# A change to a kernel

A Trainium2 kernel in Tile. Each change is traced through the code before it is run; then its result is given, and at the end why.

## The inputs

From the reference program:

~~~python
D_MODEL = 2048
BATCH = 1
SEQ = 512
DEPTH = 1
D_MIX = D_MODEL
HG_DK = 128
HG_DV = 128
HG_WIDTH = D_MIX // 2
HG_HEADS = HG_WIDTH // HG_DV
HG_QK = HG_HEADS * HG_DK
GDN_DK = 128
GDN_DV = 128
GDN_WIDTH = D_MIX - HG_WIDTH
GDN_HEADS = GDN_WIDTH // GDN_DV
GDN_QK = GDN_HEADS * GDN_DK
CONV_K = 4
CHUNK = 64
D_FF = 4 * D_MODEL
N_MOD = 6
EPS = 1e-6
HG_COLS = 2 * HG_QK + 2 * HG_WIDTH
GDN_CONV_CH = 2 * GDN_QK + GDN_WIDTH
GDN_COLS = GDN_CONV_CH + GDN_WIDTH + 2 * GDN_HEADS
IN_COLS = HG_COLS + GDN_COLS
kernel_name = "hybrid_hgrn2_gdn_parallel_heads_adaln"
_drawn_inputs = setup_inputs
def setup_inputs(seed: int = 0) -> dict:
    key = jax.random.key(seed)
    ks = jax.random.split(key, 20)
    f32 = jnp.float32
    nrm = lambda k, s, sc: jax.random.normal(k, s, f32) * sc
    gain = lambda k, s: 1.0 + 0.05 * jax.random.normal(k, s, f32)
    dtv = jnp.exp(jax.random.uniform(ks[13], (DEPTH, GDN_HEADS), f32, np.log(1e-3), np.log(1e-1)))
    return {
        "x": nrm(ks[0], (BATCH, SEQ, D_MODEL), 1.0),
        "c": nrm(ks[1], (BATCH, D_MODEL), 1.0),
        "w_ada": nrm(ks[2], (DEPTH, D_MODEL, N_MOD * D_MODEL), 0.5 * D_MODEL ** -0.5),
        "b_ada": nrm(ks[3], (DEPTH, N_MOD * D_MODEL), 0.02),
        "pre_mix_norm": gain(ks[4], (DEPTH, D_MODEL)),
        "post_mix_norm": gain(ks[5], (DEPTH, D_MODEL)),
        "pre_ffn_norm": gain(ks[6], (DEPTH, D_MODEL)),
        "post_ffn_norm": gain(ks[7], (DEPTH, D_MODEL)),
        "w_in": nrm(ks[8], (DEPTH, D_MODEL, IN_COLS), D_MODEL ** -0.5),
        "hg_lb_logits": nrm(ks[9], (DEPTH + 1, HG_HEADS, HG_DK), 0.5),
        "hg_norm": gain(ks[10], (DEPTH, HG_DV)),
        "gdn_conv_w": nrm(ks[11], (DEPTH, CONV_K, GDN_CONV_CH), CONV_K ** -0.5),
        "gdn_a_log": jnp.log(jax.random.uniform(ks[12], (DEPTH, GDN_HEADS), f32, 1.0, 16.0)),
        "gdn_dt_bias": dtv + jnp.log(-jnp.expm1(-dtv)),
        "gdn_norm": gain(ks[14], (DEPTH, GDN_DV)),
        "w_out": nrm(ks[15], (DEPTH, D_MIX, D_MODEL), D_MIX ** -0.5),
        "w_ff1": nrm(ks[16], (DEPTH, D_MODEL, D_FF), D_MODEL ** -0.5),
        "w_ff2": nrm(ks[17], (DEPTH, D_FF, D_MODEL), D_FF ** -0.5),
    }
def setup_inputs(seed=0):
    import zlib
    import numpy as np
    out = dict(_drawn_inputs(seed))
    spreads = {}
    factors = {'post_mix_norm': 3.543,
     'pre_ffn_norm': 3.63,
     'post_ffn_norm': 3.941,
     'hg_norm': 4.553,
     'gdn_norm': 5.726}
    for name, (base, spread) in spreads.items():
        noise = np.random.default_rng([zlib.crc32(name.encode()), seed]).standard_normal(out[name].shape)
        drawn = base * np.exp(spread * noise) if base else spread * noise
        out[name] = __import__('jax').numpy.asarray(drawn.astype(out[name].dtype))
    for name, factor in factors.items():
        out[name] = (out[name] * factor).astype(out[name].dtype)
    return out
~~~

## The kernel

This version passes the check below. Parts that the changes do not touch are left out, as marked.

~~~python
from contextlib import ExitStack
import concourse.bass as bass
import concourse.tile as tile
from concourse import mybir
from concourse._compat import with_exitstack
from concourse.masks import make_identity
F32 = mybir.dt.float32
F32R = mybir.dt.float32r
I16 = mybir.dt.int16
BF16 = mybir.dt.bfloat16
AF = mybir.ActivationFunctionType
ALU = mybir.AluOpType
P = 128
# ... lines 14 to 21 left out
NLAST = 5
# ... lines 23 to 31 left out
T = 512
D = 2048
KT = D // P
# ... lines 35 to 50 left out
GROUPS = [(0,), (1,)] + [(k, k + 1) for k in range(2, KT, 2)]
# ... lines 52 to 54 left out
def by_tiles(name, a):
    import numpy as np
    if name == "w_ada":
        w = a[0].reshape(P, KT, -1)
        out = []
        for g, j in SLOTS:
            n = len(GROUPS[g]) * P
            nr = 512 // n
            for seg in (1, 0):
                c0 = seg * D + GROUPS[g][0] * P
# ... lines 65 to 87 left out
def steps_of(key, n, k, quarter, ways):
    out = []
    for i in ORDER:
        for t in range(n):
            c, d, e = ((key, q, t) for q in ("11", "22", "12"))
            src = lambda j, q: quarter(q, t) if ways[j] == "dma" else (key, q, t)
            loads, raw, then = {
# ... lines 95 to 109 left out
def ff2_steps(jobs):
    out = []
    for s, (key, k, quarter) in enumerate(jobs):
        after = jobs[s + 1] if s + 1 < len(jobs) else None
        for i in ORDER3 if after is None else ORDER2:
            for t in range(2):
                c, d, e, f = ((key, q, t) for q in ("11", "22", "12", "n"))
                raw = {1: c, 2: (key, "21", t), 6: f, 5: c, 7: e, 3: d, 4: f}[i]
                loads = [(raw, quarter("21", t))] if i == 2 else []
                then = {1: [("dma", c, quarter("12", t))], 6: [("dma", f, quarter("21", t))]}.get(i, [])
                if after is not None and (i, t) in ((5, 1), (4, 0)):
                    l2, s2 = first_sums(after[0], 1 if i == 4 else 0, after[2])
                    loads, then = loads + l2, then + s2
                if s == 0 and (i, t) == (1, 0):
                    l2, s2 = first_sums(key, 1, quarter)
# ... lines 125 to 127 left out
class WeightStream:
    def __init__(self, nc, pool, plan, load_ahead, split_ahead, bufs):
        self.nc, self.pool, self.plan = nc, pool, plan
        self.la, self.sa, self.bufs = load_ahead, split_ahead, bufs
        self.on_get = None
        self.on_load = None
        self.alt = None
        self.pool_l = ()
        self.nl = self.ns = self.ng = 0
        self.raw, self.hl = {}, {}
# ... lines 138 to 148 left out
        self.held = {}
        self.nt = 0
        self.slots = None
        self.spare = []
        self.pairs = [None]
    def _tag(self):
        key = self.loads[self.nl][0]
# ... lines 156 to 171 left out
    def _load(self):
        key, ap = self.loads[self.nl]
        e = self._tag()
        assert e is not None, key
        tag, pool, nb = e
        i = self.nt
        self.nt += 1
        self.held.setdefault(tag, []).append((key, i))
        if hasattr(pool, "tile"):
            raw = pool.tile([P, 1024], F32, tag=tag, name=f"raw{i}", bufs=nb)
        else:
            raw = pool
        self.nc.sync.dma_start(out=raw, in_=ap)
        self.raw[key] = raw
# ... lines 186 to 188 left out
    def _pair(self, i):
        kind = self.pairs.pop(0)
        self.pairs.append(kind)
        if kind is None:
            return (self.pool.tile([P, 1024], F32R, tag="wh", name=f"wh{i}", bufs=self.bufs[1]),
                    self.pool.tile([P, 1024], F32R, tag="wl", name=f"wl{i}", bufs=self.bufs[2]))
        if kind == "2":
            return (self.wide.tile([P, 1024], F32R, tag="wh2", name=f"wh{i}", bufs=1),
                    self.wide.tile([P, 1024], F32R, tag="wl2", name=f"wl{i}", bufs=1))
        w = self.wide.tile([P, 2048], F32R, tag=kind, name=f"w{i}", bufs=1)
        return w[:, :1024], w[:, 1024:]
    def _split(self):
        i = self.ns
        while self.nl < self.upto[i]:
            self._load()
        e = self.plan[i]
        step = e[1][0] == "step"
        key = e[3] if step else i
        raw = self.raw[key]
        self.uses[key] -= 1
        if not step and len(e) > 2:
            if isinstance(self.alt, list):
                h, lo = self.alt.pop(0)
            else:
                h, lo = (self.alt.tile([P, 1024], F32R, tag=t, name=f"{t}{i}", bufs=e[2]) for t in ("wh", "wl"))
        else:
# ... lines 215 to 221 stand in the diff
            lo.rearrange("p (k n) -> p k n", k=k),
        )
        self.ns += 1
        if step:
            for how, out, *src in e[4]:
                if out not in self.raw:
                    self.raw[out] = self.spare.pop(0)
                    self.spare.append(self.raw[out])
                o = self.raw[out]
                if how == "dma":
                    self.uses[out] -= 1
                    self.nc.gpsimd.dma_start(out=o, in_=src[0], accum_op=ALU.add)
                else:
                    for k_ in [out] + src:
                        self.uses[k_] -= 1
                    eng = self.nc.gpsimd if how == "pool" else self.nc.vector
                    eng.tensor_tensor(out=o, in0=self.raw[src[-1]], in1=self.raw[src[0]], op=ALU.add)
    def get(self, key):
        i = self.ng
        assert self.plan[i][0] == key, (self.plan[i][0], key)
        n = len(self.plan)
        st = min(n, i + 1 + (len(self.pairs) - 1 if len(self.pairs) > 1 else self.sa))
        if len(self.pairs) > 1:
            while self.ns < st:
                self._split()
            while self.nl < len(self.loads) and self._free():
                self._load()
        else:
            while self.nl < min(len(self.loads), self.upto[i] + self.la) and isinstance(self.loads[self.nl][0], int):
                self._load()
                while self.ns < min(self.nl, st):
                    self._split()
            while self.ns < st:
                self._split()
        self.ng += 1
        if self.on_get is not None:
            self.on_get()
        return self.hl.pop(i)
# ... lines 260 to 267 left out
):
    nc = tc.nc
    PSUM = bass.MemoryType.PSUM
    xf = x[0]
    outf = out[0]
    Wi = w_in[: KT * NH * P * 1024].rearrange("(i p n) -> i p n", p=P, n=1024)
    Wab = w_in[KT * NH * P * 1024 :].rearrange("(p n) -> p n", p=P)
    const = ctx.enter_context(tc.tile_pool(name="const", bufs=1))
    big = ctx.enter_context(tc.tile_pool(name="big", bufs=1))
    wpool = ctx.enter_context(tc.tile_pool(name="wpool", bufs=2))
    dram = ctx.enter_context(tc.tile_pool(name="dram", bufs=1, space=bass.MemoryType.DRAM))
    def wrow(W, r, nb):
        return W[r // 256 * 4 + nb], 2
    start_blocks, start_units = START_BLOCKS, START_UNITS
    NB_FF = DFF // P
    RB = 4
    NR = NB_FF // RB
    plan = []
    for i, (k0, nk, bls) in enumerate(start_units):
        plan.append((("in", i), (Wi[i], 8)))
    for i, col in enumerate(IN1_COLS):
# ... lines 289 to 294 stand in the diff
            for nb in nbs:
                e = (("out", r, nb), wrow(w_out, r * P, nb))
                other = (nb == 3 and i >= 8 - NLAST) or (nb == 0 and len(nbs) == 2 and i > 0)
                plan.append(e + (NLAST,) if other else e)
# ... lines 299 to 305 stand in the diff
        return lambda q, t: wrow(w_ff2, rs[t] * RB * P + (int(q[0]) - 1) * 256, m + 2 * (int(q[1]) - 1))[0]
    CHUNKS = [(0, NR - 1)] + [(r, r + 1) for r in range(1, NR - 1, 2)]
    for r in range(1, NR):
        plan += steps_of(("f1", r), 2, 8, f1_quarter(r), WAYS1)
    jobs = [(("s2", c_, m), 2, f2_quarter(rs, m)) for c_, rs in enumerate(CHUNKS) for m in range(2)]
    l2, s2 = first_sums(jobs[0][0], 0, jobs[0][2])
    e = plan[-2]
    plan[-2] = e[:2] + (e[2] + l2, e[3], e[4] + s2)
    plan += ff2_steps(jobs)
    psx = ctx.enter_context(tc.tile_pool(name="psx", bufs=1, space=PSUM))
    def bank(tag, name):
        return psx.tile([P, T], F32, tag=tag, name=name, bufs={"pj": PJ, "wg": 5 - PJ}.get(tag, 1))
    clock = [0.0]
    def mm(ps, lhsT, rhs, start=True, stop=True, cost=None, chain=False):
        nc.tensor.matmul(ps, lhsT=lhsT, rhs=rhs, start=start, stop=stop, skip_group_check=chain)
# ... lines 321 to 328 left out
    def tp(ps, in_):
        nc.tensor.transpose(out=ps, in_=in_, identity=ident)
        clock[0] += 0.107
    ws = WeightStream(nc, wpool, plan, 3, 1, (3, 2, 2, 3))
    ws.start()
    ident = const.tile([P, P], F32, name="ident")
    make_identity(nc, ident)
    ones = const.tile([P, P], F32, name="ones")
    nc.gpsimd.memset(ones, 1.0)
    onesr = const.tile([P, P], F32R, name="onesr")
    nc.gpsimd.tensor_copy(out=onesr, in_=ones)
# ... lines 340 to 381 left out
    hH = big.tile([P, KT, T], F32R, tag="hH", name="hH")
    hL = big.tile([P, KT, T], F32R, tag="hL", name="hL")
# ... lines 384 to 388 left out
    sc1f = const.tile([P, KT], F32, name="sc1f")
    shf = const.tile([P, KT], F32, name="shf")
# ... lines 391 to 431 left out
    def column_sum(ps, i, a, w, start=True, stop=True, cost=0.08, chain=False):
# ... lines 433 to 441 left out
    def mm3(ps, aH, aL, bH, bL, start, stop, chain=False):
        mm(ps, aH, bH, start, False, chain=chain)
        mm(ps, aH, bL, False, False, chain=chain)
        mm(ps, aL, bH, False, stop, chain=chain)
    partst = ExitStack()
    part_pool = partst.enter_context(tc.tile_pool(name="part", bufs=1))
# ... lines 448 to 453 left out
    def mt(tag, name, bufs=1, shape=(P, T), dt=F32):
# ... lines 455 to 460 left out
        nc.scalar.copy(out=up[:, 3:], in_=u)
# ... lines 462 to 513 left out
    sp = startst.enter_context(tc.tile_pool(name="start", bufs=1))
# ... lines 515 to 523 left out
    oT = big.tile([P, 16, T], F32, tag="y", name="xo")
# ... lines 525 to 546 left out
        nc.scalar.copy(out=convT, in_=pv[:, :96])
    pv = sm("pv")
    nc.tensor.transpose(out=pv[:, :114], in_=vec, identity=ident[:114, :114])
    nc.scalar.copy(out=vecT, in_=pv[:, :114])
# ... lines 551 to 571 left out
    junk = sp.tile([P, 1024], BF16, name="junkx")
    rstd = sp.tile([P, 4], F32, name="rstdx")
    stage = sp.tile([P, 4, T], F32, name="stage")
# ... lines 575 to 577 left out
    def x_thread():
        yield "xload", 0
        early[0] = bank("sg", "pt0")
        pr = bank("sh", "prx")
        def spread(tok, dg):
            ts = slice(tok * P, (tok + 1) * P)
            mm(pr[:, ts], ones, dg)
            nc.vector.tensor_copy(out=R1[:, ts], in_=pr[:, ts])
        for tok in range(4):
            for hf in range(2):
# ... lines 588 to 590 left out
                nc.scalar.activation(out=junk, in_=xn4[:, tok, hf * 1024 : (hf + 1) * 1024], func=AF.Square,
                                     accum_out=ssx2[:, hf, tok : tok + 1])
# ... lines 593 to 597 left out
            dg = sp.tile([P, P], F32, tag="dgx", bufs=2, name=f"dgx{tok}")
# ... lines 599 to 614 left out
            partial[bl] = part_pool.tile([P, T], F32, tag="part", bufs=6, name=f"part{nm}")
# ... lines 616 to 667 left out
        for kt in range(KT):
# ... lines 669 to 671 left out
        nc.scalar.copy(out=abT, in_=pab[:32, :])
# ... lines 673 to 793 left out
        for tok in range(4):
# ... lines 795 to 883 left out
    def halves(ps, lhsT, rhs, gs=(0, 1)):
# ... lines 885 to 893 left out
        ps = pj(f"pj{col}")
        for hf in range(2):
# ... lines 896 to 901 left out
    def finish_head(name, slot, osb, sso, nw, gate, rq=None):
        rs = mt("rs" + name[0], f"rs{name}", 1, (P, NCH))
# ... lines 904 to 925 left out
        junk = mt("junk", f"junk{h}", 1, (P, P), BF16)
# ... lines 927 to 932 left out
        kt = mt("kt", f"kt{h}", 2, (P, NCH, P))
# ... lines 934 to 947 left out
        rs = mt("ya", f"rsm{h}", 1, (P, NCH, P))
# ... lines 949 to 996 left out
    def gdn_rec(h):
# ... lines 998 to 1001 left out
        junk = mt("junkq", f"junkq{h}", 1, (P, P), BF16)
# ... lines 1003 to 1014 left out
        at = mt("at", f"at{h}", 1, (P, NCH, P))
# ... lines 1016 to 1037 left out
        for l, extra in ((4, values), (5, queries)):
            py = pw(f"py{h}_{l}")
            halves(py, lambda s, ch: Ap[s, ch, s], lambda s, ch: Ud[s, ch, :])
            Y = mt("ya", f"Y{h}_{l}", 1, (P, NCH, P))[:, :, :64]
# ... lines 1042 to 1057 left out
        nc.scalar.copy(out=U[:64, :, :64], in_=Ud[:64])
        nc.scalar.copy(out=U[64:, :, 64:], in_=Ud[64:])
        py = pw(f"py{h}_6")
        for ch in range(NCH):
            mm(py[:64, ch, :64], Ap[64:, ch, :64], Ud[64:, ch, :])
        Y = mt("ya", f"Y{h}_6", 1, (P, NCH, P))[:, :, :64]
# ... lines 1064 to 1070 left out
        kt, vb = d["kt"], d["vb"]
        sso = mt("sso", f"sso{h}", 1, (P, NCH))
        S = None
        for ch in range(NCH):
            cs = slice(ch * P, (ch + 1) * P)
            if ch == 0:
                R = vb[:, 0, :]
            else:
                p1 = pq(f"p1_{h}_{ch}")
                mm(p1, kT[:, cs], S)
                R = mt("R", f"R{h}_{ch}", 2, (P, P))
# ... lines 1082 to 1102 left out
            if ch < NCH - 1:
                S = Sn
# ... lines 1105 to 1117 left out
    def hg_rec(h):
        d = heads[("h", h)]
        f, KS, qs, QP, vT = (d[k] for k in ("f", "KS", "qs", "QP", "v"))
        at = mt("hat", f"hat{h}", 1, (P, NCH, P))
# ... lines 1122 to 1129 left out
        for l in range(7):
            b = 1 << l
            nb = T // (2 * b)
# ... lines 1133 to 1158 left out
        nc.scalar.copy(out=vk, in_=pv)
# ... lines 1160 to 1165 left out
        nc.scalar.copy(out=kk[:, : NCH - 1], in_=pk[:, : NCH - 1])
# ... lines 1167 to 1169 left out
        junk = mt("hjunk", f"hjunk{h}", 1, (P, P), BF16)
        S = None
        for ch in range(NCH):
            cs = slice(ch * P, (ch + 1) * P)
# ... lines 1174 to 1186 left out
            if ch < NCH - 1:
                S = Sn
# ... lines 1189 to 1198 left out
    gacc = []
    def ada_tile(name):
        return part_pool.tile([P, T], F32, tag="part", bufs=6, name=name)
# ... lines 1202 to 1206 left out
    def ada_rest():
        todo = list(ada_chunks())
        tiles = {}
        accs_ = {}
        late = []
        def finish(seg, cb, acc):
# ... lines 1213 to 1218 left out
            dst, bias = (sc1f, b_scf) if seg == 4 else (shf, b_shf)
# ... lines 1220 to 1222 left out
            ks = slice(4 * cb, 4 * cb + 4)
# ... lines 1224 to 1245 left out
    def ada_gtf():
# ... lines 1247 to 1251 left out
            g = mids[0].tile([P, 2, T], F32R, tag="gs", bufs=1, name=f"gsplit{cb}")
# ... lines 1253 to 1260 left out
        for i in range(len(seq) + LOOK + 7):
# ... lines 1262 to 1264 left out
            if queue and i >= LOOK:
# ... lines 1266 to 1269 left out
                if r == KT - 1:
                    bgt = ada_tile(f"bgf{cb}")[0:1, :]
                    nc.sync.dma_start(out=bgt, in_=b_ada[:, 5 * D + cb * 512 : 5 * D + (cb + 1) * 512])
# ... lines 1273 to 1281 left out
    gsteps = ada_gtf()
    steps = ada_rest()
    pace = {"on": False, "n": 0, "done": 0}
    total = sum(1 for e in plan if e[0][0] == "in1") - 12
    def on_get():
# ... lines 1287 to 1289 left out
        while pace["done"] * total < pace["n"] * 198:
            pace["done"] += 1
            next(steps, None)
    ws.on_get = on_get
# ... lines 1294 to 1306 left out
            yield "started", 0
            yield 3.45
            yield from gdn_solve(h)
    def hg_thread():
        for h in range(NH):
            yield "hq", h
            yield "hpre", h
            yield 3.0
            yield from hg_rec(h)
            yield from hg_fin(h)
# ... lines 1317 to 1323 stand in the diff
            u = src0(*bl)
            if bl[1] == 0:
                (hpre if bl[0] == "h" else gpre)(bl[2], 0, u)
        for key, tok in (((*G0[2],), ("gpre", 0)), ((*G0[3],), ("gate_g", 0)), ((*H0[1],), ("started", 0)),
                         ((*H0[2],), ("hpre", 0)), ((*H0[3],), ("gate_h", 0))):
            if key in bls:
                tokens.add(tok)
    def fill_thread():
        for i, (k0, nk, bls) in enumerate(start_units):
            yield from start_unit(i)
            if k0 + nk < KT:
                continue
# ... lines 1336 to 1354 left out
        for i, (need, tok) in enumerate(((("hrec", 0), None), (("hrec", 0), None), (("hv", 0), ("hpre", 1)),
# ... lines 1356 to 1371 left out
        for _ in steps:
            pass
        ws.on_get = None
        for cb in range(4):
            cs = slice(cb * 512, (cb + 1) * 512)
            wp = ada_tile(f"wpost{cb}")
            nc.sync.dma_start(out=wp, in_=post_mix_norm[0, cs].partition_broadcast(P))
            ps = pj(f"pgw{cb}")
            mm(ps, ones, gacc[cb])
            nc.vector.tensor_tensor(out=gacc[cb], in0=ps, in1=wp, op=ALU.mult)
        def on_get():
            for _ in range(2):
                next(gsteps, None)
        ws.on_get = on_get
        ps3 = [pj(f"pout0_{tok}") for tok in range(3)]
# ... lines 1387 to 1395 stand in the diff
                out_mm(ps3[tok], w, r, tok, i == 0, i == 7)
                yield 0
        after.append(ps3)
    after = []
    oH = big.tile([P, 16, T], F32R, tag="hH", name="oH")
    oL = big.tile([P, 16, T], F32R, tag="hL", name="oL")
    ET = mybir.EngineType
    fill = [fill_thread(), None]
    clock[0] = dma[0] = X_IN
    ws.on_load = on_load
    with tc.manual_schedule(engines={ET.PE, ET.Activation, ET.SP}):
        run([ada_thread(), x_thread(), mod_thread()], fill, True, SLACK1)
    startst.close()
    pools["mix"] = mixst.enter_context(tc.tile_pool(name="mix", bufs=1))
    with tc.manual_schedule(engines={ET.PE, ET.SP}):
        run([gdn_thread(), hg_thread(), solve_thread()], fill, False, SLACK)
    mixst.close()
    mixAst.close()
    x2d = dram.tile([T, D], F32, name="x2d")
    gd = [dram.tile([7, P, 2, T], F32, name=f"gd{r}") for r in range(NR)]
    with ExitStack() as st:
# ... lines 1417 to 1453 stand in the diff
        for nb in range(1, 4):
            ps4 = [bank("pj", f"pout{nb}_{tok}") for tok in range(3)] + [bank("sg", f"pout{nb}_3")]
            n = 8 if nb < 3 else 8 - NLAST
            for i, r in enumerate(OUT_PAIRS[:n]):
                if nb == 1:
                    out_mm(ps03, ws.get(("out", r, 0)), r, 3, i == 0, i == 7)
                w = ws.get(("out", r, nb))
                for tok in range(4):
                    out_mm(ps4[tok], w, r, tok, i == 0, i == 7)
# ... lines 1463 to 1521 stand in the diff
        def ybank(name):
            return bank("wg", name)
        def zbank(name):
# ... lines 1525 to 1533 stand in the diff
            G = gslots(r)
            nc.vector.tensor_tensor(out=S[:, 0], in0=G[:, 3], in1=G[:, 0], op=ALU.subtract)
            nc.vector.scalar_tensor_tensor(out=S[:, 1], in0=S[:, 0], scalar=-1.0, in1=G[:, 1],
                                           op0=ALU.mult, op1=ALU.subtract)
            nc.vector.tensor_tensor(out=S[:, 2], in0=G[:, 1], in1=G[:, 0], op=ALU.subtract)
            nc.vector.scalar_tensor_tensor(out=S[:, 3], in0=S[:, 1], scalar=-1.0, in1=G[:, 2],
                                           op0=ALU.mult, op1=ALU.subtract)
        def split_to(src, H, L):
            nc.scalar.copy(out=H.bitcast(F32R), in_=src)
            nc.vector.tensor_tensor(out=L.bitcast(F32R), in0=src, in1=H.bitcast(F32), op=ALU.subtract)
        parts = {}
        def g_split(r, grp):
            G = gslots(r)
            if grp == 0:
                for u in range(2):
                    split_to(S[:, 2 * u : 2 * u + 2], Yv[:, 12 + 2 * u : 14 + 2 * u], S[:, 2 * u : 2 * u + 2])
                parts[(r, 0)] = [(0, 4, 0, Yv[:, 12:16]), (0, 4, 1, S)]
                return
            for u in (slice(0, 1), slice(1, 3)):
                split_to(G[:, 1:4][:, u], Yv[:, 12:15][:, u], G[:, 1:4][:, u])
            parts[(r, 1)] = [(4, 7, 0, Yv[:, 12:15]), (4, 7, 1, G[:, 1:4])]
        def g_last(i):
# ... lines 1556 to 1563 left out
            elif i == 4:
                nc.vector.tensor_tensor(out=S[:, 0], in0=G[:, 3], in1=G[:, 0], op=ALU.subtract)
                nc.vector.scalar_tensor_tensor(out=S[:, 1], in0=S[:, 0], scalar=-1.0, in1=G[:, 1],
                                               op0=ALU.mult, op1=ALU.subtract)
                to(6, S[:, 1])
                nc.vector.tensor_tensor(out=S[:, 2], in0=G[:, 1], in1=G[:, 0], op=ALU.subtract)
                to(5, S[:, 0])
                nc.vector.scalar_tensor_tensor(out=S[:, 3], in0=S[:, 1], scalar=-1.0, in1=G[:, 2],
                                               op0=ALU.mult, op1=ALU.subtract)
                to(7, S[:, 2])
                to(3, S[:, 3])
        def g_store(r, grp):
            for i0, i1, h, v in parts.pop((r, grp)):
                nc.sync.dma_start(out=gd[r][i0:i1, :, h, :].rearrange("s p n -> p s n"),
                                  in_=v.rearrange("p s j n -> p s (j n)"))
        A = {}
        def h_sums():
            bufs = {i: (xbuf(i, 0, f"h{i}H"), xbuf(i, 1, f"h{i}L")) for i in (5, 6, 7)}
            for i in bufs:
                A[i] = tuple(b.rearrange("p (k n) -> p k n", k=8) for b in bufs[i])
# ... lines 1584 to 1626 stand in the diff
                if j < 2:
                    for t in range(2):
                        nc.scalar.activation(out=G[:, 1 - t, j, :], in_=v[:, t, :], func=AF.Relu)
                else:
                    nc.scalar.activation(out=G[:, 2:4, j - 2, :], in_=v, func=AF.Relu)
            squared(G[:, 0:4])
            g_sums(0)
            g_split(0, 0)
        def ff1(r):
            G = gslots(r)
            xs = [xbank(f"px{r}_{u}") for u in range(2)]
            ys, es = [None] * 2, [stage(f"e{r}_{u}", (P, 4, 256)) for u in range(2)]
            for idx, i in enumerate(ORDER):
# ... lines 1640 to 1645 left out
                if r == NR - 1:
                    if idx == 4:
                        n2 = [fp.tile([P, 2048], F32, tag=t, bufs=1, name=f"n2{t}") for t in ("x51", "x61")]
                        ws.spare = [n[:, 1024 * u : 1024 * u + 1024] for n in n2 for u in range(2)]
                    for n in {1: (0,), 3: (1, 2), 4: (3,), 5: (4,), 6: (5, 6)}.get(idx, ()):
                        load_c(0, n)
                    if idx == 6:
                        g_last(7)
                        n3 = fp.tile([P, 2048], F32, tag="x71", bufs=1, name="n3")
                        ws.slots += [(f"x71{u}", n3[:, 1024 * u : 1024 * u + 1024], 1) for u in range(2)]
                        ws.pairs = ["x60", "x70"] + ws.pairs
                for u in range(2):
                    wH, wL = ws.get(("f1", r, i, u))
# ... lines 1659 to 1667 left out
                    for k in range(8):
                        mm3(ps, wH[:, k, :], wL[:, k, :], A[i][0][:, k, :], A[i][1][:, k, :],
# ... lines 1670 to 1717 left out
        held = {}
        def ff2s(c, m, end=False):
# ... lines 1720 to 1725 left out
            for idx, i in enumerate(ORDER3 if final else ORDER2):
# ... lines 1727 to 1730 left out
                if i in (1, 6, 7, 4):
                    pss_ = xs
                elif i == 2:
                    pss_ = [zbank(f"qz{c}_{m}_{tb}") for tb in range(2)]
                else:
                    if i == 5:
                        held["y"] = [ybank(f"qy{c}_{m}_{tb}") for tb in range(2)]
                    pss_ = held["y"]
                w, b = {}, cs_[(c, i)]
                last = (c, m, i) == (len(CHUNKS) - 1, 1, ORDER2[-1])
                for t, tb in ((0, 0), (1, 0), (0, 1), (1, 1)) if last else ((0, 0), (0, 1), (1, 0), (1, 1)):
# ... lines 1742 to 1744 left out
                    if True:
                        ts = slice(tb * P, (tb + 1) * P)
# ... lines 1747 to 1766 left out
        xr, Gf, junk, zl = [], [], [], []
# ... lines 1768 to 1775 left out
        def spots(tok, q0, q1):
            cs = slice(q0 * 512, q1 * 512)
            xv = xr[tok][q0 // 2][:, q0 % 2 * 512 : (q1 - q0 + q0 % 2) * 512]
            return y2[:, tok, cs], xv, outf[tok * P : (tok + 1) * P, cs]
        def add_norm(tok, q0, q1, by=nc.sync):
# ... lines 1781 to 1811 left out
                    tail = [fp.tile([P, 1024], F32, tag="rc", bufs=4, name=f"tail{u}") for u in range(2)]
# ... lines 1813 to 1858 left out
        with tc.manual_schedule(engines={ET.PE, ET.SP}):
            ff1_plain()
        with tc.manual_schedule(engines={ET.PE, ET.SP, ET.Pool}):
# ... lines 1862 to 1866 left out
        with tc.manual_schedule(engines={ET.PE, ET.SP, ET.DVE, ET.Activation, ET.Pool}):
# ... lines 1868 to 1892 left out
~~~

## The check

Each version is built for the chip and then run in the instruction-level simulator with its race detector on. The run must end, and the outputs must be finite and agree with the reference within bounds. A version can fail by a data race, a semaphore race, a deadlock, NaN or inf, wrong values, a read of memory that it has not written, or a refusal by the build. The simulator fills memory that was never written with NaN and refuses most reads of bytes that still belong to an earlier tile. Tile gives a tile its slot at its first write; tiles of one tag take their slots in the order in which the code first writes them, while other ready work may be reordered; a deadlock over slots is found when the kernel is built.

## Change 1, to the kernel above

~~~diff
--- before.py
+++ after.py
@@ -215,7 +215,7 @@
             h, lo = self._pair(i)
         self.cast = self.nc.scalar.copy(out=h, in_=raw).ins
         eng = self.nc.gpsimd if i in self.pool_l else self.nc.vector
-        eng.tensor_tensor(out=lo, in0=raw, in1=h.bitcast(F32), op=ALU.subtract)
+        self.sub = eng.tensor_tensor(out=lo, in0=raw, in1=h.bitcast(F32), op=ALU.subtract).ins
         k = e[1][1]
         self.hl[i] = (
             h.rearrange("p (k n) -> p k n", k=k),
@@ -289,6 +289,7 @@
         for hf in range(2):
             plan.append((("in1", col, hf), (Wi[len(start_units) + 2 * i + hf], 8)))
     OUT_PAIRS = [8, 0, 10, 2, 12, 4, 14, 6]
+    HSLOT = {r + i: 2 * n + i for n, r in enumerate(OUT_PAIRS) for i in (0, 1)}
     SLOT = dict(zip([r + i for r in OUT_PAIRS for i in (0, 1)], [i for i in range(16) if i % 4] + [0, 4, 8, 12]))
     for nbs in ((0,), (0, 1), (2,), (3,)):
         for i, r in enumerate(OUT_PAIRS):
@@ -299,7 +300,7 @@
     for a in range(2):
         for j in range(RB):
             e = (("f1p", j, a), (w_ff1[2 * j + a], 8))
-            plan.append(e + (1,) if (a, j) == (0, 1) else e)
+            plan.append(e + (NLAST,) if a == 0 and j >= 2 else e)
     def f1_quarter(r):
         return lambda q, t: w_ff1[2 * (RB * r + t + 2 * (int(q[1]) - 1)) + int(q[0]) - 1]
     def f2_quarter(rs, m):
@@ -1317,7 +1318,7 @@
     def out_mm(ps, w, r, tok, start, stop):
         ts = slice(tok * P, (tok + 1) * P)
         for i in range(2):
-            mm3(ps, oH[:, SLOT[r + i], ts], oL[:, SLOT[r + i], ts], w[0][:, i, :], w[1][:, i, :],
+            mm3(ps, oH[:, HSLOT[r + i], ts], oL[:, HSLOT[r + i], ts], w[0][:, i, :], w[1][:, i, :],
                 start and i == 0, stop and i == 1)
     def finish(bls):
         for bl in sorted(bls, key=lambda b: b[2] != C_GG and b[2] in (C_GQ, C_GV)):
@@ -1387,9 +1388,9 @@
         for i, r in enumerate(OUT_PAIRS):
             for j in (r, r + 1):
                 yield ("gfin", j - 8) if r >= 8 else ("hfin", j)
-                sl = SLOT[j]
-                nc.scalar.copy(out=oH[:, sl, :], in_=oT[:, sl, :])
-                nc.vector.tensor_tensor(out=oL[:, sl, :], in0=oT[:, sl, :], in1=oH[:, sl, :].bitcast(F32),
+                sl, hl = SLOT[j], HSLOT[j]
+                nc.scalar.copy(out=oH[:, hl, :], in_=oT[:, sl, :])
+                nc.vector.tensor_tensor(out=oL[:, hl, :], in0=oT[:, sl, :], in1=oH[:, hl, :].bitcast(F32),
                                         op=ALU.subtract)
             w = ws.get(("out", r, 0))
             for tok in range(3):
@@ -1417,37 +1418,154 @@
         mp = st.enter_context(tc.tile_pool(name="mid", bufs=1))
         ws.alt = mp
         mids.append(mp)
-        z = big.tile([P, 4, D], F32, tag="y", name="z")
+        z = big.tile([P, 16, T], F32, tag="y", name="z")
+        hA, hB = (o.rearrange("p s n -> p (s n)").rearrange("p (b k n) -> p b k n", b=4, k=8) for o in (oH, oL))
+        pss_ = []
         ssy = mp.tile([P, 4, 4], F32, name="ssy")
         ssm = mp.tile([P, 2, 4], F32, name="ssm")
         rsm = mp.tile([P, 2, 4], F32, name="rsm")
         junk = mp.tile([P, 1024], BF16, name="junkm")
         def scaled(ps, tok, nb):
             nc.scalar.activation(out=junk[:, :512], in_=ps, func=AF.Square, accum_out=ssy[:, tok, nb : nb + 1])
-            nc.vector.tensor_tensor(out=z[:, tok, nb * 512 : (nb + 1) * 512], in0=ps, in1=gacc[nb], op=ALU.mult)
+            nc.vector.tensor_tensor(out=z[:, 4 * nb + tok, :], in0=ps, in1=gacc[nb], op=ALU.mult)
         def post_norm(tok):
             nc.vector.tensor_reduce(out=ssm[:, 0, tok : tok + 1], in_=ssy[:, tok, :],
                                     axis=mybir.AxisListType.X, op=ALU.add)
             rsqrt_to(rsm[:, 0, tok : tok + 1], ssm[:, 0, tok : tok + 1], 1.0 / D, EPS)
-        def residual(tok):
+        xrs = {}
+        def fetch(tok):
             for hf in range(2):
-                xr = mp.tile([P, 1024], F32, tag="xr", bufs=3, name=f"xr{tok}_{hf}")
-                cs = slice(hf * 1024, (hf + 1) * 1024)
-                nc.sync.dma_start(out=xr, in_=xf[tok * P : (tok + 1) * P, cs])
-                nc.vector.scalar_tensor_tensor(out=z[:, tok, cs], in0=z[:, tok, cs], scalar=rsm[:, 0, tok : tok + 1],
-                                               in1=xr, op0=ALU.mult, op1=ALU.add)
-                nc.scalar.activation(out=junk, in_=z[:, tok, cs], func=AF.Square,
-                                     accum_out=ssy[:, tok, hf : hf + 1])
+                xrs[tok, hf] = mp.tile([P, 1024], F32, tag="xr", bufs=4, name=f"xr{tok}_{hf}")
+                nc.sync.dma_start(out=xrs[tok, hf], in_=xf[tok * P : (tok + 1) * P, hf * 1024 : (hf + 1) * 1024])
+        def add_row(tok, hf):
+            v = xrs[tok, hf].rearrange("p (q n) -> p q n", q=2)
+            nc.vector.scalar_tensor_tensor(out=v, in0=z[:, 8 * hf + tok : 8 * hf + tok + 5 : 4, :],
+                                           scalar=rsm[:, 0, tok : tok + 1], in1=v, op0=ALU.mult, op1=ALU.add)
+        def square_row(tok, hf):
+            nc.scalar.activation(out=junk, in_=xrs[tok, hf], func=AF.Square, accum_out=ssy[:, tok, hf : hf + 1])
+        def root(tok):
             nc.vector.tensor_tensor(out=ssm[:, 1, tok : tok + 1], in0=ssy[:, tok, 0:1], in1=ssy[:, tok, 1:2],
                                     op=ALU.add)
             rsqrt_to(rsm[:, 1, tok : tok + 1], ssm[:, 1, tok : tok + 1], 1.0 / D, EPS)
-        def pre_norm(tok):
-            dg = mp.tile([P, P], F32, tag="dg", name=f"dg{tok}", bufs=2)
-            nc.vector.tensor_scalar(out=dg, in0=ident, scalar1=rsm[:, 1, tok : tok + 1], scalar2=None, op0=ALU.mult)
-            if tok == 0:
-                after.append(bank("wh", "pr"))
-            nc.tensor.matmul(after[1][:, tok * P : (tok + 1) * P], lhsT=ones, rhs=dg, start=True, stop=True)
-            nc.sync.dma_start(out=x2d[tok * P : (tok + 1) * P, :], in_=z[:, tok, :])
+            for hf in range(2):
+                nc.sync.dma_start(out=x2d[tok * P : (tok + 1) * P, hf * 1024 : (hf + 1) * 1024], in_=xrs[tok, hf])
+        def row(tok, q):
+            v, rs = xrs[tok, q // 2][:, q % 2 * 512 : (q % 2 + 1) * 512], rsm[:, 1, tok : tok + 1]
+            if q % 2 == 0:
+                nc.vector.tensor_scalar(out=z[:, 4 * q + tok, :], in0=v, scalar1=rs, scalar2=None, op0=ALU.mult)
+            else:
+                nc.scalar.activation(out=z[:, 4 * q + tok, :], in_=v, func=AF.Copy, scale=rs)
+        tbank = {}
+        def turn(kt, toks):
+            q, n = kt // 4, len(toks)
+            key = (kt // 2, toks[0]) if n == 2 else kt
+            if key not in tbank:
+                tags = ("wg", "wg", "sh", "wg") if n == 2 and toks[0] == 0 else ("wg", "wg", "sh", "sg")
+                tbank[key] = bank(tags[(kt // 2 if n == 2 else kt) % 4], f"pm{kt}_{toks[0]}")
+            o = kt % 2 * 256 if n == 2 else 0
+            for i, tok in enumerate(toks):
+                nc.tensor.transpose(out=tbank[key][:, o + i * P : o + (i + 1) * P],
+                                    in_=z[:, 4 * q + tok, kt % 4 * P : (kt % 4 + 1) * P], identity=ident)
+        def half(kt, t):
+            ps = tbank[kt // 2, 2 * t][:, kt % 2 * 256 : (kt % 2 + 1) * 256].rearrange("p (a n) -> p a n", a=2)
+            q = kt // 4
+            h = z[:, 4 * q + 2 * t : 4 * q + 2 * t + 2, kt % 4 * P : (kt % 4 + 1) * P]
+            H, L = (v[:, 3 * t, kt, :].rearrange("p (a n) -> p a n", a=2) for v in (hA, hB))
+            nc.scalar.activation(out=h, in_=ps, func=AF.Identity, scale=sc1f[:, kt : kt + 1], bias=shf[:, kt : kt + 1])
+            nc.scalar.copy(out=H, in_=h)
+            nc.vector.tensor_tensor(out=L, in0=h, in1=H.bitcast(F32), op=ALU.subtract)
+        def part(j, t, w, k):
+            mm3(pss_[j][:, t * 256 : (t + 1) * 256], w[0][:, k, :], w[1][:, k, :], hA[:, 3 * t, k, :],
+                hB[:, 3 * t, k, :], t == 0 and k == 0, False, True)
+        def last_block(ps4, wl_):
+            n = 8 - NLAST
+            def mms(tok, lo=0, hi=NLAST):
+                for i in range(lo, hi):
+                    out_mm(ps4[tok], wl_[i], OUT_PAIRS[n + i], tok, False, i == NLAST - 1)
+            def begin(tok):
+                scaled(ps4[tok], tok, 3)
+                post_norm(tok)
+            w = [ws.get(("f1p", 0, 0))]
+            ws.alt = [(mp.tile([P, 1024], F32R, tag="gs", bufs=1, name="w2h"),
+                       mp.tile([P, 1024], F32R, tag="wx", bufs=1, name="w2l"))]
+            w.append(ws.get(("f1p", 1, 0)))
+            ws.sa = 0
+            w.append(ws.get(("f1p", 2, 0)))
+            ws.alt = mp
+            mms(0)
+            begin(0)
+            for hf in range(2):
+                add_row(0, hf)
+                square_row(0, hf)
+            mms(1)
+            root(0)
+            begin(1)
+            for q in range(4):
+                row(0, q)
+            fetch(2)
+            for hf in range(2):
+                add_row(1, hf)
+                square_row(1, hf)
+            mms(2)
+            root(1)
+            row(1, 0)
+            row(1, 1)
+            begin(2)
+            for i in range(NLAST):
+                mms(3, i, i + 1)
+                if i < 4:
+                    turn(2 * i, (0, 1))
+                    turn(2 * i + 1, (0, 1))
+                if i == 2:
+                    half(0, 0)
+                    add_row(2, 0)
+                    half(1, 0)
+                    add_row(2, 1)
+            half(2, 0)
+            square_row(2, 0)
+            half(3, 0)
+            square_row(2, 1)
+            row(1, 2)
+            root(2)
+            half(4, 0)
+            begin(3)
+            half(5, 0)
+            half(6, 0)
+            fetch(3)
+            add_row(3, 0)
+            half(7, 0)
+            row(2, 1)
+            square_row(3, 0)
+            add_row(3, 1)
+            row(2, 0)
+            square_row(3, 1)
+            root(3)
+            pss_.extend(bank(t, f"pf0_{j}") for j, t in enumerate(("pj", "pj", "pj", "wh")))
+            for k in range(8):
+                for j in range(3):
+                    part(j, 0, w[j], k)
+            row(3, 0)
+            row(3, 1)
+            for kt in range(4):
+                turn(kt, (2, 3))
+            for k in range(8):
+                half(k, 1)
+                if k < 4:
+                    row(k % 2 + 2, 2)
+                    row((1, 2, 3, 3)[k], 3) if k < 3 else None
+                for j in range(3):
+                    part(j, 1, w[j], k)
+                if k + 4 < 8:
+                    turn(k + 4, (2, 3))
+                if k == 5:
+                    ws._split()
+            w3 = ws.get(("f1p", 3, 0))
+            turn(8, range(4))
+            for k in range(8):
+                mm3(pss_[3].rearrange("p (t n) -> p t n", t=2), w3[0][:, k, :], w3[1][:, k, :], hA[:, 0:4:3, k, :],
+                    hB[:, 0:4:3, k, :], k == 0, False, True)
+                if k in (1, 3, 5):
+                    turn(9 + k // 2, range(4))
         for tok in range(3):
             scaled(after[0][tok], tok, 0)
         ps03 = bank("sh", "pout0_3")
@@ -1463,59 +1581,36 @@
             if nb == 1:
                 scaled(ps03, 3, 0)
             wl_ = [ws.get(("out", r, nb)) for r in OUT_PAIRS[n:]]
-            for tok in range(4):
-                for i, r in enumerate(OUT_PAIRS[n:]):
-                    out_mm(ps4[tok], wl_[i], r, tok, False, i == NLAST - 1)
-                if nb < 3:
+            if nb < 3:
+                for tok in range(4):
                     scaled(ps4[tok], tok, nb)
-                    continue
-                if tok >= 1:
-                    residual(tok - 1)
-                scaled(ps4[tok], tok, nb)
-                post_norm(tok)
-                if tok >= 2:
-                    pre_norm(tok - 2)
-        for _ in gsteps:
-            pass
-        ws.on_get = None
-        residual(3)
-        pre_norm(2)
-        pre_norm(3)
+                continue
+            for _ in gsteps:
+                pass
+            ws.on_get = None
+            fetch(0)
+            fetch(1)
+            with tc.manual_schedule(engines={ET.PE, ET.SP, ET.DVE, ET.Activation}):
+                last_block(ps4, wl_)
     partst.close()
     with ExitStack() as st:
         fp = st.enter_context(tc.tile_pool(name="ff", bufs=1))
         def stage(name, shape=(P, 1024)):
             return fp.tile(list(shape), F32, tag="st", bufs=2, name=name)
-        R = fp.tile([P, T], F32, tag="wl2", bufs=1, name="R")
-        nc.vector.tensor_copy(out=R, in_=after[1])
-        hs = [fp.tile([P, 1024], F32, tag=t, bufs=nb, name=f"hs{t}{i}") for t, nb in (("rc", 4), ("raw2", 3), ("wh2", 1))
-              for i in range(nb)]
         PLACE = {1: 0, 2: 1, 4: 2, 3: 3}
         def xbuf(i, q, name):
             return fp.tile([P, 2048], F32R, tag=f"x{i}{q}", bufs=1, name=name)
-        x50 = xbuf(5, 0, "wa")
-        ws.alt = [(x50[:, :1024], x50[:, 1024:])]
-        for kt in range(KT):
-            ps = bank(("wg", "wg", "sh", "sg")[kt % 4], f"pm{kt}")
-            for tok in range(4):
-                nc.tensor.transpose(out=ps[:, tok * P : (tok + 1) * P], in_=z[:, tok, kt * P : (kt + 1) * P],
-                                    identity=ident)
-            if kt == 0:
-                hA = big.tile([P, 4, 8, 256], F32R, tag="hH", name="hA")
-                hB = big.tile([P, 4, 8, 256], F32R, tag="hL", name="hB")
-            ht = stage(f"h2t{kt}", (P, T))
-            nc.vector.scalar_tensor_tensor(out=ht, in0=ps, scalar=sc1f[:, kt : kt + 1], in1=R,
-                                           op0=ALU.mult, op1=ALU.mult)
-            h = hs[kt // 2][:, kt % 2 * T : (kt % 2 + 1) * T]
-            nc.scalar.activation(out=h, in_=ht, func=AF.Identity, bias=shf[:, kt : kt + 1])
-            q = slice(0, 4, 3) if kt < 8 else slice(1, 3)
-            h2 = h.rearrange("p (t n) -> p t n", t=2)
-            nc.scalar.copy(out=hA[:, q, kt % 8, :], in_=h2)
-            eng = nc.gpsimd if kt % 3 == 2 else nc.vector
-            eng.tensor_tensor(out=hB[:, q, kt % 8, :], in0=h2, in1=hA[:, q, kt % 8, :].bitcast(F32), op=ALU.subtract)
-        Y = big.tile([P, 8192], F32, tag="y", name="Y")
+        hs = [fp.tile([P, 1024], F32, tag="rc", bufs=4, name=f"hs{i}") for i in range(4)]
+        def full(kt):
+            h = hs[kt // 2 - 4].rearrange("p (t a k n) -> p t a k n", t=2, a=2, k=2)[:, :, :, kt % 2, :]
+            nc.scalar.activation(out=h, in_=tbank[kt].rearrange("p (t a n) -> p t a n", t=2, a=2), func=AF.Identity,
+                                 scale=sc1f[:, kt : kt + 1], bias=shf[:, kt : kt + 1])
+            H, L = (v[:, 1:3, kt - 8, :].rearrange("p t (a n) -> p t a n", a=2) for v in (hA, hB))
+            nc.scalar.copy(out=H, in_=h)
+            nc.vector.tensor_tensor(out=L, in0=h, in1=H.bitcast(F32), op=ALU.subtract)
+        Y = z.rearrange("p s n -> p (s n)")
         y2 = Y.rearrange("p (t n) -> p t n", t=4)
-        nx, ny, nz = [0], [0], [0]
+        nx, ny, nz = [4], [0], [0]
         def xbank(name):
             nx[0] += 1
             return bank(("pj", "pj", "pj", "wh")[(nx[0] - 1) % 4], name)
@@ -1525,9 +1620,9 @@
             nz[0] += 1
             return bank(("sg", "sh")[nz[0] % 2], name)
         Yv = Y.rearrange("p (s j n) -> p s j n", s=16, j=2)
-        S = Yv[:, 8:12]
+        S = Yv[:, 4:8]
         def gslots(r):
-            return Yv[:, r % 2 * 4 : r % 2 * 4 + 4]
+            return Yv[:, 0:4] if r % 2 else Yv[:, 8:12]
         def squared(v):
             nc.scalar.activation(out=v, in_=v, func=AF.Square)
         def g_sums(r):
@@ -1584,43 +1679,50 @@
             for i, b in PLACE.items():
                 A[i] = (hA[:, b], hB[:, b])
             for kp in range(4):
-                v0, v1 = (hs[kp + d].rearrange("p (k t n) -> p k t n", k=2, t=2) for d in (0, 4))
-                s1, s2 = (stage(f"hsum{kp}_{d}", (P, 2, 2, 256)) for d in range(2))
-                nc.vector.tensor_tensor(out=s1[:, 0], in0=v1[:, :, 1, :], in1=v0[:, :, 1, :], op=ALU.subtract)
-                nc.vector.scalar_tensor_tensor(out=s1[:, 1], in0=s1[:, 0], scalar=-1.0, in1=v0[:, :, 0, :],
-                                               op0=ALU.mult, op1=ALU.subtract)
-                nc.vector.tensor_tensor(out=s2[:, 0], in0=v0[:, :, 0, :], in1=v0[:, :, 1, :], op=ALU.subtract)
-                nc.vector.scalar_tensor_tensor(out=s2[:, 1], in0=s1[:, 1], scalar=-1.0, in1=v1[:, :, 0, :],
-                                               op0=ALU.mult, op1=ALU.subtract)
+                c0 = kp % 2 * 256
+                v0 = [z[:, 4 * (kp // 2) + 2 * t : 4 * (kp // 2) + 2 * t + 2, c0 : c0 + 256] for t in range(2)]
+                v1 = [hs[kp].rearrange("p (t a m) -> p t a m", t=2, a=2)[:, t] for t in range(2)]
+                (a0, a1), (b0, b1) = ([s[:, i] for i in range(2)] for s in (
+                    stage(f"hsum{kp}_{d}", (P, 2, 2, 256)) for d in range(2)))
+                nc.vector.tensor_tensor(out=a0, in0=v1[1], in1=v0[1], op=ALU.subtract)
+                nc.vector.scalar_tensor_tensor(out=a1, in0=a0, scalar=-1.0, in1=v0[0], op0=ALU.mult, op1=ALU.subtract)
+                nc.vector.tensor_tensor(out=b0, in0=v0[0], in1=v0[1], op=ALU.subtract)
+                nc.vector.scalar_tensor_tensor(out=b1, in0=a1, scalar=-1.0, in1=v1[0], op0=ALU.mult, op1=ALU.subtract)
                 ks = slice(2 * kp, 2 * kp + 2)
-                for i, src, eng in ((5, s1[:, 0], nc.vector), (6, s1[:, 1], nc.vector), (7, s2[:, 0], nc.gpsimd),
-                                    (3, s2[:, 1], nc.gpsimd)):
-                    H, L = A[i]
-                    nc.scalar.copy(out=H[:, ks, :], in_=src)
-                    eng.tensor_tensor(out=L[:, ks, :], in0=src, in1=H[:, ks, :].bitcast(F32), op=ALU.subtract)
+                for i, src in ((5, a0), (6, a1), (7, b0), (3, b1)):
+                    src = src.rearrange("p a (k n) -> p k a n", k=2)
+                    H, L = (v[:, ks, :].rearrange("p k (a n) -> p k a n", a=2) for v in A[i])
+                    nc.scalar.copy(out=H, in_=src)
+                    nc.vector.tensor_tensor(out=L, in0=src, in1=H.bitcast(F32), op=ALU.subtract)
                 yield
         def ff1_plain():
-            pss_ = [xbank(f"pf0_{j}") for j in range(RB)]
             halves_ = h_sums()
-            def part(j, a, w, k):
-                q = slice(1, 3) if a else slice(0, 4, 3)
-                mm3(pss_[j].rearrange("p (t n) -> p t n", t=2), w[0][:, k, :], w[1][:, k, :], hA[:, q, k, :],
-                    hB[:, q, k, :], a == 0 and k == 0, a == 1 and k == 7)
-            w0, w1 = ws.get(("f1p", 0, 0)), ws.get(("f1p", 1, 0))
+            def part(j, w, k):
+                mm3(pss_[j].rearrange("p (t n) -> p t n", t=2), w[0][:, k, :], w[1][:, k, :], hA[:, 1:3, k, :],
+                    hB[:, 1:3, k, :], False, k == 7, True)
+            with tc.manual_schedule(engines={ET.DVE, ET.Activation}):
+                for kt in range(8, KT):
+                    full(kt)
+                    if kt < 12:
+                        turn(kt + 4, range(4))
+                    if kt in (8, 9):
+                        ws._split()
+            w = [ws.get(("f1p", j, 1)) for j in range(2)]
             for k in range(8):
-                for j, w in ((0, w0), (1, w1)):
-                    part(j, 0, w, k)
-            for a in range(2):
-                for j in range(2 - 2 * a, RB):
-                    if a == 1:
-                        next(halves_)
-                    if a == 1 and j == RB - 1:
-                        ws.wide = fp
-                        ws.slots = [("raw", wpool, 3), ("raw2", fp, 3)]
-                        ws.pairs = [None, "2", None]
-                    w = ws.get(("f1p", j, a))
-                    for k in range(8):
-                        part(j, a, w, k)
+                for j in range(2):
+                    part(j, w[j], k)
+            ws.sa = 1
+            ws.wide = fp
+            ws.slots = [("raw", wpool, 3), ("raw2", fp, 3)]
+            ws.pairs = ["2", None, None]
+            next(halves_)
+            next(halves_)
+            for j in range(2, RB):
+                w = ws.get(("f1p", j, 1))
+                with tc.issue_after(ws.sub):
+                    next(halves_)
+                for k in range(8):
+                    part(j, w, k)
             G = gslots(0)
             for j in range(RB):
                 v = pss_[j].rearrange("p (t n) -> p t n", t=2)
~~~

### Trace

1. Hunks in order.
 - `_split` keeps the subtract as `self.sub`.
 - `HSLOT` is added, and the `f1p` plan entries with a == 0 and j >= 2 gain a third field.
 - `out_mm` and the oH/oL writers index by `HSLOT`; oT keeps `SLOT`.
 - The mid block: z becomes [P, 16, T], hA/hB become views of oH/oL, and tag "xr" goes from 3 to 4 bufs. New helpers are `fetch`, `add_row`, `square_row`, `root`, `row`, `turn`, `half`, `part` and `last_block`, with PSUM tags wg, sh, sg, pj and wh. The R/"dg" path goes.
 - nb == 3 runs `last_block` under `manual_schedule(engines={ET.PE, ET.SP, ET.DVE, ET.Activation})`.
 - In the ff block, `full` fills b = 1, 2, `nx` starts at 4, and S and gslots move inside Y.
 - `h_sums` and `ff1_plain` are rewritten.

2. Does `HSLOT` agree between writer and reader? HSLOT[8]=0, [9]=1, [0]=2, [1]=3, [10]=4, up to [6]=14, [7]=15. `oH[:, hl, :]` is written from `oT[:, sl, :]`, and `out_mm` reads `oH[:, HSLOT[r + i], ts]`. Both sides use one map, so the values are unchanged.

3. May `half(k, 0)` overwrite oH while output matmuls remain? hA block b covers 8·256 = 2048 elements, which is four slots. b = 0 is slots 0..3, the pairs 8 and 0. The late matmuls use OUT_PAIRS[3..7], slots 6..15, so `half(0, 0)` between the `mms(3, i, i + 1)` calls touches none of them. `half(k, 1)` writes b = 3, slots 12..15, after every `mms`. `full` writes b = 1, 2 later still. The view belongs to the same tile, so the dependences are drawn.

4. In-place h in z: `turn(kt, toks)` reads z slots 4q+tok at columns kt%4·128, and `half` writes slots 4q+2t, +1 at those same columns. For kt = 5, t = 0 that is slots 4, 5, columns 128..255, after `turn(5, (0, 1))`. `h_sums` at kp = 2 takes slots 4+2t.. and columns 0..255, which are kt = 4 and 5. At kp = 3 the columns are 256..511, kt = 6 and 7. `hs[kp]` is written as (t a k n) and read as (t a m), with m = (k n). The layouts agree.

5. PSUM banks. The printed counts give pj = PJ, wg = 5 − PJ, and one each of the rest; three pj banks per output block and the four-tag cycle point to PJ = 3 and two wg. Toks (0,1): pairs 0 and 1 take the two wg banks, pair 2 takes sh, and pair 3 takes the first wg again. Its writer is at i = 3, and `half(0, 0)` and `half(1, 0)` at i = 2 free it. Toks (2,3): wg, wg, sh, then sg, and sg is freed by `begin(3)`. `pss_` takes pj three times, after `begin(0..2)`, plus wh. Then kt 8..11 take wg, wg, sh, sg, after the t = 1 halves of the pairs concerned: turn(8) comes after all eight, and so do the others. No cycle here.

6. Accumulation in `part`: start is set only at t == 0, k == 0. `first_mm` clears the bits of the whole 2 KiB bank (the Trainium skill's page "PSUM — Partial Sum Buffer"), so columns 256..511 find clear bits at t = 1 and are overwritten first. Later a = 1 parts use start False over both halves and add. That is right for each bank j.

7. Weight pairs: the get of f1p 0 splits f1p 1. Then `ws.alt` is a one-entry list, and the get of f1p 1 splits f1p 2 with `self.alt.pop(0)`. `ws.sa = 0` stops the next get from splitting f1p 3. `ws._split()` at k == 5 splits it from mp's "wh"/"wl" with e[2] = 5; those slots served the five late output weights, all consumed by `mms(3, ...)`. Consistent. The `_free` and `_tag` bodies are left out.

8. Now the "xr" slots. `bufs=4` and two tiles per token give eight tiles over four slots. Writers in code order: fetch(0) gives 0_0 and 0_1; fetch(1) gives 1_0 and 1_1; all four slots are filled. fetch(2) follows `row(0, q)` for q = 0..3 and `root(0)`'s store, so 2_0 and 2_1 take token 0's slots. Its readers stand before it on ACT, DVE and SP, so that wait ends.

9. fetch(3) comes after `half(6, 0)`. Are token 1's tiles finished by then? Rows issued before it: row(1, 0), row(1, 1) and row(1, 2). `row(tok, q)` reads `xrs[tok, q // 2]`, so 1_0 is finished with q = 0, 1 and `root(1)`'s store, and 3_0 can take its slot. Tile 1_1 is read by q = 2 and q = 3. The only row(1, 3) is in the later loop: `row((1, 2, 3, 3)[k], 3) if k < 3 else None`, at k = 0. So 1_1 is still owed a reader when the DMA into 3_1 is due.

10. Can 3_1 take some other slot? 2_0 is still to be read by `row(2, 0)`, written after `add_row(3, 1)`. 2_1 is owed row(2, 2) and row(2, 3) in the loop. 3_0 is live. All four slots are held: 2_0, 2_1, 3_0, 1_1.

11. Can the missing reader run early? row(1, 3) has q odd, so it is `nc.scalar.activation(out=z[...], in_=v, func=AF.Copy, scale=rs)` on ScalarE. Before it in ScalarE's code order stands `square_row(3, 1)`, which reads xrs[3, 1] after `add_row(3, 1)` on VectorE, which needs the DMA into 3_1. Activation, DVE and SP are all in the manual set, so their order is taken as the written one. The route through 2_0 is closed as well: `row(2, 0)` is a VectorE op (q even) standing behind `add_row(3, 1)`. Slot 2_1 needs `row(2, 3)`, behind `square_row(3, 1)` on ScalarE.

12. The cycle: DMA 3_1 waits for the release of a slot; the nearest is 1_1, after row(1, 3); row(1, 3) waits behind square_row(3, 1); that waits for add_row(3, 1); that waits for DMA 3_1. It depends on no timing.

13. The loop's repeats: k = 0..3 gives row(2, 2), row(3, 2), row(2, 2), row(3, 2). Would a second run corrupt z? It reads xrs and writes the q = 2 slots 10 and 11 with the same values, before turn(8), so it is only wasted work. For q = 3 the rows are (1), (2), (3), with row(0, 3) done earlier, so every slot 12..15 is written before turn(12). Values are complete.

14. Remaining places. S = Yv[:, 4:8] is z slots 4..7. gslots(0) = Yv[:, 8:12] sits on q = 2, read by the turns of kt 8..11, and these precede the relu writes. v0 reads slots 0..7, and the h_sums steps come before `g_sums(0)`. `next(halves_)` is called four times for four yields. Space in mid grows by one 4 KiB xr buffer and tag "wx", less dg; the pool total cannot be formed from the printed lines.

15. Weighing: slots, banks, layouts and accumulation hold elsewhere. The finding is the cycle of step 12. It is certain if manually scheduled engines keep code order, and it would be met while the build assigns slots, before any simulation. A refusal for space is possible but unsupported. The forecast is a deadlock over the "xr" slots at `fetch(3)`.

Verdict before the run: it deadlocks (chance of passing: 8 in 100).

### Result

The version deadlocked.

~~~text
DeadlockException: Deadlock detected!
Tile xr3_1_11950 (needed by I-11951, InstDMACopy from kernel.py::1439) is waiting for a slot of tag 'xr' of pool 'mid' (bufs=4); all of that tag's slots are held by xr1_1_11711, xr2_0_11812, xr2_1_11814, xr3_0_11948.
If the tiles on a line above must be live at the same time, raise bufs= for their tag or give some of them another tag.
  line 1990, in kernel: with _tile.TileContext(nc) as tc:
~~~

## Trying a fix

Steps 9 to 12 already found this. xr3_1_11950 is `fetch(3)`'s second tile; xr1_1_11711 still owes `row(1, 3)`, while xr2_0_11812, xr2_1_11814 and xr3_0_11948 hold the other slots under bufs=4. The repair must issue `row(1, 3)` before `fetch(3)` and spare the loop that call.

~~~diff
--- before.py
+++ after.py
@@ -1527,4 +1527,5 @@
             square_row(2, 1)
             row(1, 2)
+            row(1, 3)
             root(2)
             half(4, 0)
@@ -1551,7 +1552,7 @@
             for k in range(8):
                 half(k, 1)
-                if k < 4:
-                    row(k % 2 + 2, 2)
-                    row((1, 2, 3, 3)[k], 3) if k < 3 else None
+                if k < 2:
+                    row(k + 2, 2)
+                    row(k + 2, 3)
                 for j in range(3):
                     part(j, 1, w[j], k)
~~~

Both token 1 tiles now have all readers before `fetch(3)`, so its two tiles take their slots. `row(1, 3)` writes z slot 13 after `add_row(1, 1)` has read it. The loop still writes slots 10, 11, 14 and 15 before `turn(8, range(4))`. No buffer is added. The remaining risk is a fault that the first deadlock hid, in the left-out slot logic or a later pool; that weighs moderately against a likely pass. Chance of passing: 79 in 100.

The patched version passed the check.

The run confirms that, with `row(1, 3)` ahead of `fetch(3)`, the version builds and passes; the patched version was not run on a chip. The patch cures the fault for the check: token 1's tiles end before their slots are asked for. It gives up the late place of `row(1, 3)`, now on ScalarE ahead of `half(4, 0)`, and moves `row(2, 3)` and `row(3, 3)` one pass of the loop earlier. Issuing `row(1, 3)` before `fetch(3)` was one repair and not the only one, as the "must" above has it: the message also offers a larger `bufs=`, which was not tried. Dropping the repeated q = 2 rows was not tested alone. No other printed place needs mending.

## Why change 1 failed

The deciding rule comes from the check's text: a tile takes its tag's slot at its first write. When older tiles hold every slot, and each of them still has a reader that must wait behind an operation that needs the new tile, the wait for a slot closes a cycle. Before the change, `residual` loaded each "xr" tile and read it in one VectorE operation right after the load, and kept the sum in z. No tile of that tag was owed a later reader when the next was written.

On a chip. The build stops while the instructions are being ordered, so no program exists and nothing reaches a chip.

The trace in hindsight. The forecast was right, and steps 9 to 12 decided it. Step 11 rests on manual engines keeping their written order; the message agrees with that, though it names no chain. Step 5 guesses PJ = 3 from the tag pattern, step 7 leaves `_free` and `_tag` unseen, and step 14 could not form the pool total. The patched version keeps the layouts, banks, accumulation and buffer counts of the change, so the build and the simulator accept those, space included. Step 13's repeats are gone from the patched version, so its run does not test whether they are harmless; that rests on the code, where they write the same values again.

To carry over. When a change streams tiles through a tag inside a region whose engines keep written order, list at each new first write the tiles still owed a reader, and check that enough of them have their last readers placed, on their own engines, before anything that needs the new tile.
